# A change to a kernel

A Trainium2 kernel in Tile. Each change is traced through the code before it is run; then its result is given, and at the end why.

## The inputs

From the reference program:

~~~python
D_MODEL = 1024
BATCH = 1
SEQ = 4096
DEPTH = 1
ATTN_HEADS = 8
ATTN_KV_HEADS = 2
ATTN_HEAD_DIM = 64
Q_PER_KV = ATTN_HEADS // ATTN_KV_HEADS
WINDOW = 128
ATTN_BLOCK = WINDOW
ATTN_WIDTH = ATTN_HEADS * ATTN_HEAD_DIM
KV_WIDTH = ATTN_KV_HEADS * ATTN_HEAD_DIM
HGRN_HEADS = 4
HGRN_KEY_DIM = 128
HGRN_VAL_DIM = 128
HGRN_WIDTH = HGRN_HEADS * HGRN_VAL_DIM
HGRN_KEY_WIDTH = HGRN_HEADS * HGRN_KEY_DIM
HGRN_CHUNK = 32
MIX_WIDTH = ATTN_WIDTH + HGRN_WIDTH
IN_SPLITS = [ATTN_WIDTH, KV_WIDTH, KV_WIDTH, HGRN_KEY_WIDTH, HGRN_KEY_WIDTH, HGRN_WIDTH, HGRN_WIDTH]
IN_WIDTH = sum(IN_SPLITS)
N_GROUPS = 4
EXPERTS_PER_GROUP = 8
N_EXPERTS = N_GROUPS * EXPERTS_PER_GROUP
TOP_K = 2
EXPERT_FF = D_MODEL // 4
NORM_EPS = 1e-6
NEG_INF = -1e30
kernel_name = "hymba_swa_sink_hgrn2_hmoe_layer"
_drawn_inputs = setup_inputs
def setup_inputs(seed: int = 0) -> dict:
    key = jax.random.key(seed)
    ks = jax.random.split(key, 24)
    f32 = jnp.float32
    L, D = DEPTH, D_MODEL
    def nrm(k, shape, scale):
        return jax.random.normal(k, shape, f32) * scale
    return {
        "x": nrm(ks[0], (BATCH, SEQ, D), 1.0),
        "c": nrm(ks[1], (BATCH, D), 1.0),
        "ln1_pre": 1.0 + nrm(ks[2], (L, D), 0.02),
        "ln1_post": 1.0 + nrm(ks[3], (L, D), 0.02),
        "ln2_pre": 1.0 + nrm(ks[4], (L, D), 0.02),
        "ln2_post": 1.0 + nrm(ks[5], (L, D), 0.02),
        "w_ada": nrm(ks[6], (L, D, 6 * D), 0.25 * D ** -0.5),
        "b_ada": nrm(ks[7], (L, 6 * D), 0.01),
        "w_in": nrm(ks[8], (L, D, IN_WIDTH), D ** -0.5),
        "attn_sinks": nrm(ks[9], (L, ATTN_HEADS), 0.5),
        "attn_out_norm": 1.0 + nrm(ks[10], (L, ATTN_WIDTH), 0.02),
        "hgrn_lb": nrm(ks[11], (L + 1, HGRN_KEY_WIDTH), 0.1),
        "hgrn_out_norm": 1.0 + nrm(ks[12], (L, HGRN_WIDTH), 0.02),
        "w_out": nrm(ks[13], (L, MIX_WIDTH, D), MIX_WIDTH ** -0.5),
        "w_router_group": nrm(ks[14], (L, D, N_GROUPS), D ** -0.5),
        "b_router_group": nrm(ks[15], (L, N_GROUPS), 0.01),
        "w_router_expert": nrm(ks[16], (L, D, N_EXPERTS), D ** -0.5),
        "b_router_expert": nrm(ks[17], (L, N_EXPERTS), 0.01),
        "w_exp_gate": nrm(ks[18], (L, N_EXPERTS, D, EXPERT_FF), D ** -0.5),
        "w_exp_up": nrm(ks[19], (L, N_EXPERTS, D, EXPERT_FF), D ** -0.5),
        "w_exp_down": nrm(ks[20], (L, N_EXPERTS, EXPERT_FF, D), EXPERT_FF ** -0.5),
    }
def setup_inputs(seed=0):
    import zlib
    import numpy as np
    out = dict(_drawn_inputs(seed))
    spreads = {}
    factors = {'ln1_pre': 4.386,
     'ln1_post': 5.681,
     'ln2_post': 29.891,
     'attn_sinks': 26.608,
     'attn_out_norm': 5.927,
     'hgrn_lb': 8.0,
     'hgrn_out_norm': 7.603,
     'b_router_group': 8.0,
     'b_router_expert': 5.51}
    for name, (base, spread) in spreads.items():
        noise = np.random.default_rng([zlib.crc32(name.encode()), seed]).standard_normal(out[name].shape)
        drawn = base * np.exp(spread * noise) if base else spread * noise
        out[name] = __import__('jax').numpy.asarray(drawn.astype(out[name].dtype))
    for name, factor in factors.items():
        out[name] = (out[name] * factor).astype(out[name].dtype)
    return out
~~~

## The kernel

This version passes the check below. Parts that the changes do not touch are left out, as marked.

~~~python
import math
from contextlib import ExitStack
import concourse.bass as bass
import concourse.tile as tile
from concourse import mybir
from concourse.masks import make_identity
from concourse._compat import with_exitstack
F32 = mybir.dt.float32
F16 = mybir.dt.float16
FR = mybir.dt.float32r
BF = mybir.dt.bfloat16
I32 = mybir.dt.int32
# ... lines 13 to 19 left out
P = 128
D = 1024
KC = D // P
# ... lines 23 to 191 left out
class Layer:
# ... lines 193 to 235 left out
    def setup(self, ctx):
# ... lines 237 to 245 left out
        self.list_d = d.tile([4 * T, 1], I32, name="list_d")
# ... lines 247 to 249 left out
        cst = self.cst = ctx.enter_context(tc.tile_pool(name="cst", bufs=1))
        self.ident = cst.tile([P, P], F32, name="ident")
        make_identity(nc, self.ident)
        self.mhalf = cst.tile([P, 4], F32, name="mhalf")
        nc.vector.memset(self.mhalf, -0.5)
        self.cum = cst.tile([P, 36], BF, name="cum")
        self.eord = cst.tile([P, 32], I32, name="eord")
        self.place = cst.tile([P, 2, 32], F32, name="place")
        self.pm = cst.tile([32, 32], F32, name="pm")
        self.cap = cst.tile([P, 32], BF, name="cap")
        self.trows = cst.tile([P, 1], I32, name="trows")
        self.spacer = cst.tile([1, 1], F32, name="spacer")
# ... lines 262 to 264 left out
    def pow2floor(self, t):
        ti = t.bitcast(I32)
        self.nc.vector.tensor_scalar(ti, ti, 0x7F800000, None, op0=ALU.bitwise_and)
    def g_ada(self, ip, pools, pm):
# ... lines 269 to 272 left out
        H = 256
# ... lines 274 to 290 left out
        nc.vector.tensor_mul(self.cs, th, cc)
        for c in range(2 * D // H):
# ... lines 293 to 295 left out
            for k in range(KC):
                nc.tensor.matmul(rows[-1][:, c % 2], self.cs[:, k:k + 1], was[c][:, k],
# ... lines 298 to 334 left out
    def g_split(self, w16h):
        nc, isw = self.nc, self.isw
        for k in range(KC):
# ... lines 338 to 353 left out
            for c in (1, 0):
                v = slice(1024 * c, 1024 * c + 1024)
# ... lines 356 to 377 left out
    def feat(self, pool, w, hT, c0):
        pj = pool.tile([P, 2 * P], F32, name="ps_j")
        for k in range(KC):
            for i, (u, v) in enumerate(((0, 0), (0, 1), (1, 0))):
                self.nc.tensor.matmul(pj, w[:, k, u, c0:c0 + P], hT[:, k, v],
# ... lines 383 to 386 left out
    def tok(self, pool, w, hT, t, c0, n):
        pj = pool.tile([P, n], F32, name="ps_j")
        for k in range(KC):
            for i, (u, v) in enumerate(((0, 0), (0, 1), (1, 0))):
                self.nc.tensor.matmul(pj, hT[:, k, v, t * P:(t + 1) * P], w[:, k, u, c0:c0 + n],
                                      start=(k == 0 and i == 0), stop=(k == KC - 1 and i == 2))
            yield 0
        self.pj = pj
    def g_side(self, mp, pool, w16a):
        nc, a = self.nc, self.a
        wav = a["w_ada"][0].rearrange("(p k) n -> p k n", k=KC)
        ones = mp.tile([P, P], F32, name="m_ones", bufs=1)
        nc.vector.memset(ones, 1.0)
        H = 256
        mods = [(i, m, gain, c) for i, (m, gain) in
                enumerate(((2, "ln1_post"), (4, "ln2_pre"), (3, None), (5, "ln2_post"))) for c in range(D // H)]
        src = [a["w_in"][0, k * P:(k + 1) * P, 256 * i:256 * i + 256] for k in range(KC) for i in range(3)]
        src += [wav[:, k, m * D + c * H:m * D + c * H + H] for i, m, gain, c in mods for k in range(KC)]
        loaded = []
        def load():
            if len(loaded) < len(src):
                w = mp.tile([P, H], F32, name="m_w", bufs=2)
                nc.sync.dma_start(w, src[len(loaded)])
                loaded.append(w)
        load()
        for k in range(KC):
            for i in range(3):
                load()
                w = loaded[3 * k + i]
                yield [w]
                sc = self.sw[:, k:k + 1]
                if i == 2:
                    self.split16(w16a[:, k, 0, 512:], w16a[:, k, 1, 512:], w, sc)
                else:
                    hi, lo = (w16a[:, k, u, 0:512].rearrange("p (j s d) -> p s j d", s=2, d=64)[:, i]
                              for u in range(2))
                    self.split16(hi, lo, w.rearrange("p (j d) -> p j d", d=64), sc)
                yield 3000.0
        for n, (i, m, gain, c) in enumerate(mods):
            c0 = m * D + c * H
            acc = mp.tile([P, H], F32, name="m_acc", bufs=1)
            for k in range(KC):
                load()
                w = loaded[3 * KC + n * KC + k]
                yield [w]
                if k == 0:
                    nc.vector.tensor_scalar_mul(acc, w, self.cs[:, 0:1])
                else:
                    nc.vector.scalar_tensor_tensor(acc, w, self.cs[:, k:k + 1], acc, op0=ALU.mult, op1=ALU.add)
                yield 2500.0
            row = mp.tile([1, 2, H], F32, name="m_row", bufs=1)
            nc.scalar.dma_start(row[:, 0], a["b_ada"][:, c0:c0 + H])
            if gain:
                nc.scalar.dma_start(row[:, 1], a[gain][:, c * H:(c + 1) * H])
            yield
            pm = pool.tile([P, H], F32, name="ps_t")
            nc.tensor.matmul(pm, ones, acc, start=True, stop=True)
            r = mp.tile([1, H], F32, name="m_r", bufs=2)
            nc.vector.tensor_add(r, pm[0:1], row[:, 0])
            if m == 4:
                nc.vector.scalar_tensor_tensor(r, r, 1.0, row[:, 1], op0=ALU.add, op1=ALU.mult)
            elif gain:
                nc.vector.tensor_mul(r, r, row[:, 1])
            yield
            nc.sync.dma_start(self.mod_d[i][:, c * H:(c + 1) * H], r)
            yield 2500.0
    def sweep1(self, w16a):
        tc, nc, a, T = self.tc, self.nc, self.a, self.T
        NB = 2 * P
        NBLK = T // NB
        with ExitStack() as ctx:
            ent = ctx.enter_context
            wp = ent(tc.tile_pool(name="m_w", bufs=1))
            w16 = wp.tile([P, KC, 2, 2048], F16, name="w16h")
            cst = ent(tc.tile_pool(name="m_cst", bufs=1))
            xp = ent(tc.tile_pool(name="m_x", bufs=3))
            hp = ent(tc.tile_pool(name="m_h", bufs=2))
            sm = ent(tc.tile_pool(name="m_sm", bufs=4))
            ps_j = ent(tc.tile_pool(name="ps_j", bufs=3, space=PSUM))
            ps_t = ent(tc.tile_pool(name="ps_t", bufs=2, space=PSUM))
            ps_s = ent(tc.tile_pool(name="ps_s", bufs=2, space=PSUM))
            ps_o = ent(tc.tile_pool(name="ps_o", bufs=1, space=PSUM))
            bA, bB, self.sw, self.isw, self.cs = (cst.tile([P, KC], F32, name=n) for n in ("bA", "bB", "sw", "isw", "cs"))
            self.bA, self.bB = bA, bB
            it = self.it = self.cst.tile([P, 4], F32, name="it")
            itv, ith = self.itv, self.ith = it[:, 0:1], it[:, 2:3]
# ... lines 473 to 479 stand in the diff
            def g_const():
                yield 3000.0
                lbt = cst.tile([P, 2, 4], F32, name="lbt")
                for r in range(2):
# ... lines 484 to 493 stand in the diff
                lw = cst.tile([P, 4, 4], F32, name="lw")
                nc.vector.tensor_max(lw[:, 0], lbt[:, 0], lbt[:, 1])
                yield
                nc.vector.tensor_sub(lw[:, 1], lbt[:, 0], lw[:, 0])
                nc.vector.tensor_sub(lw[:, 2], lbt[:, 1], lw[:, 0])
                yield
                nc.scalar.activation(lw[:, 1:3], lw[:, 1:3], AF.Exp)
                yield
                nc.vector.tensor_add(lw[:, 3], lw[:, 1], lw[:, 2])
                yield
                nc.vector.reciprocal(lw[:, 3], lw[:, 3])
                nc.vector.tensor_mul(lw[:, 0], lw[:, 1], lw[:, 3])
                yield
                nc.vector.tensor_scalar(f1, lw[:, 0], -0.5, 0.5, op0=ALU.mult, op1=ALU.add)
                nc.vector.tensor_add(f0, lw[:, 0], f1)
            st = {}
            xf = a["x"][0]
            def load_x(b):
                for t in range(2):
                    x = xp.tile([P, D], F32, name="x")
                    nc.sync.dma_start(x, xf[(2 * b + t) * P:(2 * b + t + 1) * P, :])
                    st["x", 2 * b + t] = x
            def g_h(b, delay):
                yield delay
                ss = sm.tile([P, 2], F32, name="ssx")
                for t in range(2):
                    yield [st["x", 2 * b + t]]
                    if not t:
                        hT = hp.tile([P, KC, 2, NB], F16, name="hT")
                    nc.scalar.activation(hT[:, 2 * t:2 * t + 2].rearrange("p k u n -> p (k u n)"),
                                         st["x", 2 * b + t], AF.Square, accum_out=ss[:, t:t + 1])
                yield
                r = self.rstd(sm, ss, 2, D, "rx")
                yield
                for t in range(2):
                    x = st["x", 2 * b + t]
                    nc.vector.tensor_scalar_mul(x, x, r[:, t:t + 1])
                    yield
                for kk in range(KC // 2):
                    yield ["ps_t", st["x", 2 * b], st["x", 2 * b + 1]]
                    pt = ps_t.tile([P, 2, NB], F32, name="ps_t")
                    for k2 in range(2):
                        for t in range(2):
                            k = 2 * kk + k2
                            nc.tensor.transpose(pt[:, k2, t * P:(t + 1) * P],
                                                st["x", 2 * b + t][:, k * P:(k + 1) * P], self.ident)
                    while "bound" not in self.ready:
                        yield WAIT
                    hf = hp.tile([P, 2, NB], F32, name="hf", bufs=2)
                    for k2 in range(2):
                        k = 2 * kk + k2
                        nc.vector.tensor_scalar(hf[:, k2], pt[:, k2], bA[:, k:k + 1], bB[:, k:k + 1],
                                                op0=ALU.mult, op1=ALU.add)
                    yield [hf]
                    nc.scalar.activation(hT[:, 2 * kk:2 * kk + 2, 0], hf, AF.Copy)
                    yield
                    nc.gpsimd.tensor_tensor(hT[:, 2 * kk:2 * kk + 2, 1], hf, hT[:, 2 * kk:2 * kk + 2, 0],
                                            op=ALU.subtract)
                    yield [hf]
                st["hT", b] = hT
                yield [hT]
                nc.sync.dma_start(self.hT_d[b], hT)
            def g_in(b):
                while ("hT", b) not in st:
                    yield WAIT
                hT = st["hT", b]
                yield [hT]
                while b >= 2 and ("o", 2 * b - 3) not in st:
                    yield WAIT
                fs = hg.tile([P, 4, NB], F32, name="fs", bufs=2)
                for h in range(4):
                    yield from self.feat(ps_j, w16, hT, 512 + h * P)
                    th = pp.tile([P, NB], F32, name="th")
                    nc.scalar.activation(th, self.pj, AF.Tanh, scale=ith)
                    nc.vector.tensor_scalar(fs[:, h], th, f1[:, h:h + 1], f0[:, h:h + 1],
                                            op0=ALU.mult, op1=ALU.add)
                st["f", b] = fs
                qs = hg.tile([P, 4, NB], F32, name="qs", bufs=2)
                for h in range(4):
                    yield from self.feat(ps_j, w16, hT, h * P)
# ... lines 574 to 584 left out
                    iv = pp.tile([P, 512], F32, name="iv", bufs=3)
                    nc.scalar.activation(iv, self.pj, AF.Copy, scale=itv)
                    st["i", n] = iv
                    yield from self.tok(ps_j, w16, hT, t, 1536, 512)
                    th = pp.tile([P, 512], F32, name="thg")
                    nc.scalar.activation(th, self.pj, AF.Tanh, scale=ith)
                    gv = pp.tile([P, 512], F32, name="gv", bufs=3)
                    nc.vector.tensor_scalar_mul(gv, self.pj, ith)
                    nc.vector.scalar_tensor_tensor(gv, th, 1.0, gv, op0=ALU.add, op1=ALU.mult)
                    st["g", n] = gv
            def t4():
                return hg.tile([P, 4, NB], F32, name="t4", bufs=4)
            def g_hgrn(b):
                while b and ("o", 2 * b - 1) not in st or ("f", b) not in st:
                    yield WAIT
                fs = st["f", b]
                lf = t4()
                yield [fs]
                self.load_act_set(5)
                nc.scalar.activation(lf, fs, AF.Ln)
                self.load_act_set(0)
                yield [lf]
                lff = lf.rearrange("p (c h) n -> p c (h n)", c=2)
                rf = reset.rearrange("p c n -> p (c n)")
                for c in range(2):
                    nc.vector.tensor_tensor_scan(lff[:, c], rf, lff[:, c], 0.0, ALU.mult, ALU.add)
                    yield
                bs = lf.rearrange("p h (s n) -> p (h s) n", n=64)
                dt = t4()
                de = dt.rearrange("p h (s n) -> p (h s) n", n=64)
                nc.vector.tensor_tensor(de, bs, bs[:, :, 31:32].to_broadcast([P, 16, 64]), op=ALU.subtract)
                yield
                ed = t4()
                nc.scalar.activation(ed, dt, AF.Exp)
                nc.scalar.activation(dt, dt, AF.Exp, scale=-1.0)
                be = bs.rearrange("p (x s) n -> p x s n", s=2)
                ar = sm.tile([P, 8, 6], F32, name="ar", bufs=2)
                r0, r1 = be[:, :, 0, 31], be[:, :, 1, 31]
                e0, e1 = be[:, :, 0, 63], be[:, :, 1, 63]
                nc.vector.tensor_copy(ar[:, :, 0], r0)
                nc.vector.tensor_add(ar[:, :, 1], r1, e0)
                nc.vector.tensor_sub(ar[:, :, 3], e1, r1)
                nc.vector.tensor_sub(ar[:, :, 2], e0, r0)
                nc.vector.tensor_add(ar[:, :, 4], ar[:, :, 2], r1)
                nc.vector.tensor_add(ar[:, :, 2], ar[:, :, 2], e1)
                nc.vector.tensor_add(ar[:, :, 5], e0, e1)
                nc.vector.tensor_scalar(fs, fs, -1.0, 1.0, op0=ALU.mult, op1=ALU.add)
                yield [ar]
                nc.scalar.activation(ar, ar, AF.Exp)
                while ("q", b) not in st:
                    yield WAIT
                qs = st["q", b]
                yield [ed, qs]
                nc.vector.tensor_mul(qs, qs, ed)
                yield [dt, qs]
                k4 = fs.rearrange("p h (x s n) -> p (h x) s n", s=2, n=64)
                d4 = dt.rearrange("p h (x s n) -> p (h x) s n", s=2, n=64)
                kh = hg.tile([P, 8, 3, 64], F32, name="kh")
                for s in range(2):
                    nc.vector.tensor_tensor(kh[:, :, 2 * s], k4[:, :, s], d4[:, :, s], op=ALU.mult)
                    yield
                nc.vector.tensor_tensor(kh[:, :, 1], kh[:, :, 0],
                                        ar[:, :, 4:5].to_broadcast([P, 8, 64]), op=ALU.mult)
                yield
                ke = t4().rearrange("p h (x s n) -> p (h x) s n", s=2, n=64)
                qb = t4().rearrange("p h (x s n) -> p (h x) s n", s=2, n=64)
                q4 = qs.rearrange("p h (x s n) -> p (h x) s n", s=2, n=64)
                for s in range(2):
                    nc.vector.tensor_tensor(ke[:, :, s], kh[:, :, 2 * s],
                                            ar[:, :, 2 + s:3 + s].to_broadcast([P, 8, 64]), op=ALU.mult)
                    yield
                    nc.vector.tensor_tensor(qb[:, :, s], q4[:, :, s],
                                            ar[:, :, s:s + 1].to_broadcast([P, 8, 64]), op=ALU.mult)
                    yield
                for t in range(2):
                    n = 2 * b + t
                    while ("i", n) not in st:
                        yield WAIT
                    v = st["i", n]
                    pa = ps_s.tile([P, 4, P], F32, name="ps_s")
# ... lines 665 to 679 stand in the diff
                    for h in range(4):
                        nc.tensor.transpose(pk[:, h], ke[:, 2 * h + t].rearrange("p s n -> p (s n)"), self.ident)
                    keT = hg.tile([P, 4, P], F32, name="keT", bufs=2)
                    self.copy(keT, pk)
                    yield [keT, v]
                    S = st["S"]
                    pS = ps_s.tile([P, 4, P], F32, name="ps_s")
                    for h in range(4):
                        nc.tensor.matmul(pS[:, h], keT[:, h], v[:, h * P:(h + 1) * P], start=True, stop=True)
                    Sn = hg.tile([P, 4, P], F32, name="S", bufs=2)
                    for h in range(4):
                        nc.vector.scalar_tensor_tensor(Sn[:, h], S[:, h], ar[:, 2 * h + t, 5:6], pS[:, h],
                                                       op0=ALU.mult, op1=ALU.add)
                    st["S"] = Sn
                    yield [aT, S]
                    po = ps_o.tile([P, 4, P], F32, name="ps_o")
                    for h in range(4):
                        nc.tensor.matmul(po[:, h], aT[:, h], v[:, h * P:(h + 1) * P], start=True, stop=False)
                        nc.tensor.matmul(po[:, h], qb[:, 2 * h + t], S[:, h], start=False, stop=True)
                    while ("g", n) not in st:
                        yield WAIT
                    gv = st["g", n]
                    o2 = hg.tile([P, 4, P], F32, name="oh", bufs=2)
                    nc.scalar.activation(o2, po, AF.Square)
                    yield [o2, gv]
                    ss = sm.tile([P, 4], F32, name="ssh")
                    nc.vector.tensor_reduce(ss, o2, axis=AX.X, op=ALU.add)
                    o = hg.tile([P, 4, P], F32, name="oh", bufs=2)
                    nc.vector.tensor_tensor(o, po, gv.rearrange("p (h d) -> p h d", h=4), op=ALU.mult)
                    yield [ss]
                    r = self.rstd(sm, ss, 4, P, "rh")
                    yield
                    nc.vector.tensor_tensor(o, o, r.rearrange("p (h o) -> p h o", o=1).to_broadcast([P, 4, P]),
                                            op=ALU.mult)
                    yield
                    nc.sync.dma_start(self.hg_d[n], o.rearrange("p h d -> p (h d)"))
                    st["o", n] = True
            wv = Weave(self.clock)
            with tc.tile_pool(name="i_p", bufs=1) as ip:
                load_x(0)
                for line in (self.g_win(ip), self.g_split(w16), self.g_bound(ip), g_h(0, 0),
                             self.g_ada(ip, (ps_s, ps_j), ps_o.tile([P, 4, P], F32, name="ps_o")[:, 0])):
                    wv.add(line)
                wv.add(g_const())
                wv.finish()
            pp = ent(tc.tile_pool(name="m_p", bufs=2))
            hg = ent(tc.tile_pool(name="m_hg", bufs=1))
            S0 = hg.tile([P, 4, P], F32, name="S", bufs=2)
            nc.vector.memset(S0, 0.0)
            st["S"] = S0
            load_x(1)
            gside = self.g_side(xp, ps_t, w16a)
            def slice_side(k):
                for _, v in zip(range(k), gside):
                    yield v
            for b in range(NBLK):
                if b + 1 < NBLK:
                    wv.add(g_h(b + 1, 8000.0))
                wv.add(slice_side(-(-368 // NBLK)))
                wv.add(g_hgrn(b))
                wv.run(g_in(b))
                if b + 2 < NBLK:
                    load_x(b + 2)
            wv.add(gside)
            wv.finish()
    def sweep2(self, w16a):
        tc, nc, a, T, NT = self.tc, self.nc, self.a, self.T, self.NT
        NB = 2 * P
        NBLK = T // NB
        RB = 4
        batch = [RB * i for i in range(NT // RB)] + [NT - 2, NT]
        c16 = 2.0 ** -19
        with ExitStack() as ctx:
            ent = ctx.enter_context
            cst = ent(tc.tile_pool(name="n_cst", bufs=1))
            wp = ent(tc.tile_pool(name="n_w", bufs=1))
            hp = ent(tc.tile_pool(name="n_h", bufs=2))
            pp = ent(tc.tile_pool(name="n_p", bufs=2))
            at = ent(tc.tile_pool(name="n_at", bufs=1))
            op = ent(tc.tile_pool(name="n_o", bufs=2))
            sm = ent(tc.tile_pool(name="n_sm", bufs=2))
            rt = ent(tc.tile_pool(name="n_rt", bufs=1))
            ps_j = ent(tc.tile_pool(name="ps_j", bufs=3, space=PSUM))
            ps_t = ent(tc.tile_pool(name="ps_t", bufs=2, space=PSUM))
            ps_s = ent(tc.tile_pool(name="ps_s", bufs=2, space=PSUM))
# ... lines 765 to 771 left out
            qsc = cst.tile([P, 2], F32, name="qsc")
            nc.vector.tensor_scalar_mul(qsc[:, 1:2], self.itv, 1.0 / c16)
            nc.vector.scalar_tensor_tensor(qsc[:, 0:1], qsc[:, 1:2], 0.125, qsc[:, 1:2], op0=ALU.mult, op1=ALU.mult)
            slope = cst.tile([P, 8], F32, name="slope")
            for h in range(8):
                nc.vector.memset(slope[:, h:h + 1], -(2.0 ** -(h + 1)))
            big = cst.tile([P, 2], F32, name="big")
# ... lines 779 to 781 left out
            distm = cst.tile([P, 2 * P], F32, name="distm")
            dist = op.tile([P, 2 * P], F32, name="ym", bufs=3)
            far = op.tile([P, 2 * P], F32, name="ym", bufs=3)
            nc.gpsimd.iota(dist, pattern=[[-1, 2 * P]], base=P, channel_multiplier=1,
# ... lines 786 to 788 left out
            nc.vector.tensor_scalar(far, dist, float(P), big[:, 0:1], op0=ALU.is_ge, op1=ALU.mult)
            nc.vector.tensor_add(distm, distm, far)
            sinkb = cst.tile([P, 8], F32, name="sinkb")
            nc.scalar.dma_start(sinkb, self.bcast(a["attn_sinks"], 8))
            jp = op.tile([P, P], I32, name="ym", bufs=3)
            nc.gpsimd.iota(jp, pattern=[[1, P]], base=0, channel_multiplier=-1)
            before = cst.tile([P, P], BF, name="before")
            nc.vector.tensor_scalar(before, jp, 0.0, None, op0=ALU.is_gt)
            ones = cst.tile([P, P], BF, name="ones")
            nc.vector.memset(ones, 1.0)
            down = cst.tile([P, 8], F32, name="down")
            nc.gpsimd.iota(down, pattern=[[-1, 8]], base=8, channel_multiplier=0, allow_small_or_imprecise_dtypes=True)
            idi = cst.tile([P, NT], I32, name="idi")
            nc.gpsimd.iota(idi, pattern=[[P, NT]], base=0, channel_multiplier=1)
# ... lines 803 to 808 left out
            filli = op.tile([P, T // 32], I32, name="ym", bufs=3)
# ... lines 810 to 815 left out
            br = cst.tile([P, 36], F32, name="br")
            nc.scalar.dma_start(br[:, 0:4], self.bcast(a["b_router_group"], 4))
            nc.scalar.dma_start(br[:, 4:36], self.bcast(a["b_router_expert"], 32))
            G1, A2, B2 = (cst.tile([P, D], F32, name=f"mod{i}") for i in range(3))
            for i, t in enumerate((G1, A2, B2)):
                nc.scalar.dma_start(t, self.mod_d[i].to_broadcast([P, D]))
# ... lines 822 to 824 left out
            rs = cst.tile([P, 8], F32, name="rs")
# ... lines 826 to 836 left out
            wr16 = cst.tile([P, KC, 2, 36], F16, name="wr16")
            self.split16(wr16[:, :, 0], wr16[:, :, 1], wr, rs[:, 6:7])
            gn = cst.tile([P, KC], F32, name="gn")
# ... lines 840 to 872 left out
            def g_attn(n):
# ... lines 874 to 883 left out
                for jj in range(2):
                    ps = [ps_s.tile([P, 2, 2 * P], F32, name="ps_s") for _ in range(2)]
                    for j2 in range(2):
                        for g in range(2):
                            r = slice(64 * g, 64 * g + 64)
# ... lines 889 to 939 left out
                def pv(g):
# ... lines 941 to 950 left out
                    nc.vector.tensor_tensor(o, o, den[:, 1, 4 * g:4 * g + 4].rearrange("p (h o) -> p h o", o=1)
                                            .to_broadcast([P, 4, 64]), op=ALU.mult)
# ... lines 953 to 1063 left out
            def g_route(m):
# ... lines 1065 to 1069 left out
                def bc(v, n):
                    return v.rearrange("p (b o) -> p b o", o=1).to_broadcast([P, B, n])
                def first(dst, s, v, vmax, n, fi):
                    d = down[:, 8 - n:][:, None, :].to_broadcast([P, B, n])
# ... lines 1074 to 1098 left out
                nc.vector.tensor_tensor(et, lg[:, :, 4:36].rearrange("p b (g e) -> p b e g", g=4),
                                        g1[:, :, None, :].to_broadcast([P, B, 8, 4]), op=ALU.mult)
# ... lines 1101 to 1116 left out
                for c in range(2):
                    nc.vector.tensor_tensor(oh[:, c].rearrange("p b (g e) -> p b g e", g=4),
                                            g1.rearrange("p b (g o) -> p b g o", o=1).to_broadcast([P, B, 4, 8]),
                                            o8[:, c][:, :, None, :].to_broadcast([P, B, 4, 8]), op=ALU.mult)
# ... lines 1121 to 1127 left out
                nc.tensor.matmul(pr, ones, cum[:, None, :].to_broadcast([P, B, 36]), start=False, stop=B == 1)
                for j in range(B - 1):
                    nc.tensor.matmul(pr[:, j + 1:], ones, mm[:, j:j + 1].to_broadcast([P, B - 1 - j, 36]),
# ... lines 1131 to 1134 left out
                cs = rt.tile([P, 36], BF, name="cs")
                with nc.allow_low_precision("small integers"):
                    nc.vector.tensor_reduce(cs, mm.rearrange("p b e -> p e b"), axis=AX.X, op=ALU.add)
# ... lines 1138 to 1153 left out
                sl = rt.tile([P, 3, RB], I32, name="sl", bufs=2)[:, :, :B]
# ... lines 1155 to 1166 left out
                nc.vector.tensor_add(cum, cum, cs)
# ... lines 1168 to 1182 left out
            def g_order():
# ... lines 1184 to 1196 left out
                ei, ef = cut(32, 2, I32), cut(32, 2)
                nc.gpsimd.iota(ei[:, 0:1], pattern=[[0, 1]], base=0, channel_multiplier=1)
                col, g32 = cut(32, 32), cut(32, 32)
                nc.gpsimd.iota(col, pattern=[[1, 32]], base=0, channel_multiplier=0,
                               allow_small_or_imprecise_dtypes=True)
                nc.gpsimd.iota(g32.rearrange("p (g e) -> p g e", e=8), pattern=[[1, 4], [0, 8]], base=0,
                               channel_multiplier=0, allow_small_or_imprecise_dtypes=True)
# ... lines 1204 to 1236 left out
                nc.vector.tensor_copy(ew, ef[:, 0:1].to_broadcast([32, P]))
                yield free
                pm4 = cut(32, P)
                nc.vector.tensor_copy(pm4.rearrange("p (r j) -> p r j", j=4),
                                      pm.rearrange("p (r o) -> p r o", o=1).to_broadcast([32, 32, 4]))
# ... lines 1242 to 1246 left out
                pi, pj = cut(P, 1, I32), cut(P, 1)
                nc.gpsimd.iota(pi, pattern=[[0, 1]], base=0, channel_multiplier=1)
# ... lines 1249 to 1269 left out
            nc.vector.tensor_copy(w, counts().to_broadcast([32, P]))
# ... lines 1271 to 1275 left out
    def order(self, cp, rp, rps):
# ... lines 1277 to 1283 left out
        oi = rp.tile([P, 32], I32, name="oi")
# ... lines 1285 to 1290 left out
        self.nover = cp.tile([P, 1], I32, name="nover")
# ... lines 1292 to 1304 left out
        self.tokid = cp.tile([P, P], I32, name="tok")
        nc.vector.tensor_scalar_min(self.tokid, pt[:, 0], float(T - 1))
        yield
        self.yrow = cp.tile([P, P], I32, name="yrow")
        nc.vector.tensor_tensor(self.yrow.rearrange("p (g n) -> p g n", g=4),
                                pt[:, 1].rearrange("p (g n) -> p g n", g=4),
                                gbase[:, 0:4].rearrange("p (g o) -> p g o", o=1).to_broadcast([P, 4, 32]),
# ... lines 1312 to 1314 left out
    def over(self, rp):
        nc, T, oc, eid = self.nc, self.T, self.oc, self.place[:, 0]
        pi = rp.tile([P, 1], I32, name="pi")
        nc.gpsimd.iota(pi, pattern=[[0, 1]], base=0, channel_multiplier=1)
# ... lines 1319 to 1331 left out
        nc.vector.tensor_tensor(o2[:, 2].rearrange("p (g e) -> p g e", g=4),
                                oh.rearrange("p (g e) -> p g e", g=4),
                                self.gbase[:, 0:4].rearrange("p (g o) -> p g o", o=1).to_broadcast([P, 4, 8]),
# ... lines 1335 to 1339 left out
    def list_rows(self, cp, rp):
# ... lines 1341 to 1343 left out
        nc.gpsimd.iota(q, pattern=[[P, NT]], base=0, channel_multiplier=1,
# ... lines 1345 to 1347 left out
        gi = rp.tile([P, 4], I32, name="gi")
# ... lines 1349 to 1359 left out
        for i in range(3):
            t = rp.tile([P, NT], F32, name="tq")
            nc.vector.tensor_scalar(t, q, gbase[:, i + 1:i + 2], step[:, i:i + 1], op0=ALU.is_ge, op1=ALU.mult)
# ... lines 1363 to 1365 left out
        self.lrow = cp.tile([P, NT], I32, name="lrow")
        nc.vector.tensor_copy(self.lrow, row)
    def experts(self):
# ... lines 1369 to 1373 left out
        with ExitStack() as ctx:
# ... lines 1375 to 1393 left out
            nc.scalar.dma_start(G2, self.mod_d[3].to_broadcast([P, D]))
# ... lines 1395 to 1485 left out
            with tc.For_i(0, n_over, 1) as it:
                pidx = self.over(rp)
                of = fp.tile([P, 3], F32, name="of")
                nc.sync.dma_start(of, self.over_d[bass.ds(it, 1), :].to_broadcast([P, 3]))
                oi = fp.tile([P, 4], I32, name="oi")
# ... lines 1491 to 1613 left out
            ti = cp.tile([P, NT], I32, name="ti")
# ... lines 1615 to 1661 left out
def kernel_body(ctx, tc, *args):
# ... lines 1663 to 1667 left out
    with tc.tile_pool(name="wa", bufs=1) as wpa:
# ... lines 1669 to 1695 left out
~~~

## The check

Each version is built for the chip and then run in the instruction-level simulator with its race detector on. The run must end, and the outputs must be finite and agree with the reference within bounds. A version can fail by a data race, a semaphore race, a deadlock, NaN or inf, wrong values, a read of memory that it has not written, or a refusal by the build. The simulator fills memory that was never written with NaN and refuses most reads of bytes that still belong to an earlier tile. Tile gives a tile its slot at its first write; tiles of one tag take their slots in the order in which the code first writes them, while other ready work may be reordered; a deadlock over slots is found when the kernel is built.

## Change 1, to the kernel above

~~~diff
--- before.py
+++ after.py
@@ -473,7 +473,7 @@
             self.bnd = cst.tile([P, 2, KC], F32, name="bnd")
             self.ready, self.rows = set(), {}
             reset = cst.tile([P, 8, 64], F32, name="reset")
-            mask = cst.tile([P, 4, 32], I32, name="mask")
+            mask = cst.tile([P, 2, 64], I32, name="mask")
             aTb = [cst.tile([P, 4, P], F32, name=f"aT{i}") for i in range(2)]
             f0 = cst.tile([P, 4], F32, name="f0")
             f1 = cst.tile([P, 4], F32, name="f1")
@@ -484,10 +484,10 @@
                     nc.scalar.dma_start(lbt[:, r], a["hgrn_lb"][r].rearrange("(h p) -> p h", p=P))
                 nc.vector.memset(reset, 1.0)
                 nc.vector.memset(reset[:, :, 0:1], 0.0)
-                ji = cst.tile([P, 32], I32, name="ji")
-                nc.gpsimd.iota(ji, pattern=[[1, 32]], base=0, channel_multiplier=-1)
-                for i in range(4):
-                    nc.vector.tensor_scalar(mask[:, i], ji, -32.0 * i, None, op0=ALU.is_ge)
+                ji = cst.tile([P, 64], I32, name="ji")
+                nc.gpsimd.iota(ji, pattern=[[1, 64]], base=0, channel_multiplier=-1)
+                for s in range(2):
+                    nc.vector.tensor_scalar(mask[:, s], ji, -64.0 * s, None, op0=ALU.is_ge)
                 for t in aTb:
                     nc.vector.memset(t, 0.0)
                 yield 20000.0
@@ -665,15 +665,14 @@
                     for h in range(4):
                         x = 2 * h + t
                         kx = kh[:, x].rearrange("p s n -> p (s n)")
-                        for i in range(4):
-                            m, c0 = 32 * (i + 1), 64 * (i // 2)
-                            nc.tensor.matmul(pa[0:m, h, 32 * i:32 * i + 32], kx[:, c0:c0 + m],
-                                             q4[:, x, i // 2, 32 * (i % 2):32 * (i % 2) + 32],
+                        for s in range(2):
+                            m = 64 * (s + 1)
+                            nc.tensor.matmul(pa[0:m, h, 64 * s:64 * s + 64], kx[:, 64 * s:64 * s + m], q4[:, x, s],
                                              start=True, stop=True)
                     aT = aTb[t]
-                    for i in range(4):
-                        m, cs = 32 * (i + 1), slice(32 * i, 32 * i + 32)
-                        nc.vector.copy_predicated(aT[0:m, :, cs], mask[0:m, i][:, None, :].to_broadcast([m, 4, 32]),
+                    for s in range(2):
+                        m, cs = 64 * (s + 1), slice(64 * s, 64 * s + 64)
+                        nc.vector.copy_predicated(aT[0:m, :, cs], mask[0:m, s][:, None, :].to_broadcast([m, 4, 64]),
                                                   pa[0:m, :, cs])
                     yield 0
                     pk = ps_t.tile([P, 4, P], F32, name="ps_t")
~~~

### Trace

1. The diff, hunk by hunk.
   - Hunk 1: `mask` changes from `[P, 4, 32]` I32 to `[P, 2, 64]` I32, in pool `m_cst`.
   - Hunk 2: `ji` goes from 32 to 64 columns. The iota pattern becomes `[[1, 64]]`, and two compares write `mask[:, s]` against `-64.0 * s`.
   - Hunk 3, matmuls: four matmuls per head (32 queries, 32 to 128 keys) become two (64 queries, 64 or 128 keys), into `pa`, tag `ps_s`.
   - Hunk 3, copies: four `copy_predicated` from `pa` into `aT` become two.

2. Space. `mask` keeps 128 int32, or 512 bytes per partition. `ji` grows from 128 to 256 bytes. The growth is small, so it likely fits. The tags and their buffer counts stay the same.

3. Mask values. `ji[p, j] = j - p`. For s=0 the test is `j - p >= 0`, so key p is at or before query j. For s=1 the test is `j - p >= -64`, which is key p at or before query 64 + j. Before, `-32.0 * i` gave key p at or before query 32i + j. At query 40, the old block i=1, j=8 gives p <= 40, and the new s=0, j=40 gives p <= 40. At query 127 both give p <= 127. The accepted set is identical. The compare reads 64 columns, all of which the iota wrote.

4. Key columns. `kh` is `[P, 8, 3, 64]`, and `kx` flattens the last two dims to 192 columns. New s=0: m=64, columns 0:64, which is segment 0. New s=1: m=128, columns 64:192, which is segments 1 and 2. The old i=3 used columns 64:192 and old i=1 used 0:64. Segments 0 and 2 come from `kh[:, :, 2 * s]` and segment 1 from `kh[:, :, 1]`, all written before the `t` loop. The key references agree with the old ones.

5. Query operand. `q4[:, x, s]` is `[128, 64]`, dense, from `qs`. `x = 2 * h + t` runs from 0 to 7, inside the `(h x)` dim of size 8. The contraction is over 128 partitions on both sides, and the output is 64 or 128 partitions by 64 columns. The shapes are legal.

6. PSUM coverage. `pa` is 4 × 128 × 4 = 2048 bytes per partition, one bank. For each h the writes are `[0:64, h, 0:64]` and `[0:128, h, 64:128]`. The reads are `pa[0:64, :, 0:64]` and `pa[0:128, :, 64:128]`. Every byte read was written, and partitions 64:128 of columns 0:64 are neither written nor read.

7. Accumulation bits. Each matmul has `start=True, stop=True`. The Trainium skill's PSUM page states that `first_mm` clears the has_written bits of the whole bank on the written quadrants and leaves the data. No later matmul adds to these columns, so clearing the bits loses nothing.

8. Ordering. The PE writes `pa` and VectorE reads it. Both are instructions that Tile tracks, so the semaphores are generated. `copy_predicated` has `pa` as its PSUM data input and `mask` in SBUF as its other input, so only one tensor input is in PSUM. Both SBUF and PSUM operands start at partition 0. No ordering or operand fault appears.

9. Persistence of `aT`. `aTb` is memset to 0 once, and accepted positions are overwritten on each trip. By step 3 the accepted positions match the old ones, so rejected positions hold 0 for ever. Whatever `pa` holds there does not reach `aT`.

10. What is in the newly computed, rejected positions? The old i=0 paired keys 0..31 with queries 0..31, and the old i=1 paired keys 0..63 with queries 32..63. The new s=0 also pairs keys 32..63 with queries 0..31. Let b be the scan of `lf`, a falling sum of ln f, restarted every 64. `dt` is b minus its entry at 31. The query carries exp(b_i - b_31), and the key carries exp(b_31 - b_j) through `scale=-1.0`. The product is exp(b_i - b_j), which exceeds 1 when j is after i.

11. How far does this reach? In the old code the worst anti-causal pairs were (i=0, j=31) and (i=32, j=63), 31 steps each. In the new code the worst is (i=0, j=63), 63 steps. The same doubling holds in the second half, where old i=2 used m=96 and so left out keys 96..127 for queries 64..95, while s=1 now takes all 128.

12. Size of a step. `f = f1 * th + f0` with f1 = 0.5 - 0.5·lb and f0 = lb + f1, so f = lb + (1 - lb)·sigmoid(z). lb is a softmax over two rows of `hgrn_lb`, each of standard deviation 0.1 × 8 = 0.8, so the logit has deviation about 1.13. Over 512 channels the lowest logit is near -3.4, giving lb near 0.03 and ln f as low as -3.5. `ln1_pre` is scaled by 4.386, so z has deviation near 4.4 (the lines scaling it are partly left out, taken as undoing the fp16 scaling).

13. Sum for such a channel. For negative z, ln f averages about -2.4; for positive z about -0.16. The mean is about -1.28 per token, deviation about 1.27. Over 31 steps: mean near -40, deviation near 7, so even four deviations give about e^68, finite in fp32 (limit near e^88.7). Over 63 steps: mean near -81, deviation near 10. One block in five or so of that channel passes e^88, and there are 64 blocks of 64 tokens, with several other low-lb channels.

14. Do the operands themselves overflow? Each factor spans at most 32 steps, as in the old code, so `kh` and `qs` stay finite. The product is formed inside the fp32 matmul, so `pa` receives inf or NaN there. These positions are in the range that `copy_predicated` reads.

15. Does it reach an output? By step 9 the predicate drops those positions, so `aT` and `po` should stay finite and correct. The failure is then inf or NaN on the way: written by the PE and read by VectorE. Whether the simulator stops on a non-finite intermediate is not settled by the printed code, and the Trainium skill does not say.

16. Remaining places: `pk`, `pS`, `po` and their waits are untouched, and `ps_s` still takes `pa` then `pS` per trip.

17. Weighing. Indices, coverage, mask and ordering hold. The one fault found is the 63-step exponent range in discarded score entries, which these inputs very probably push past fp32; the 32-column split had kept it to 31 steps. The forecast is a non-finite value on the way, with a pass if only the outputs are examined, since the predicate drops the bad entries.

Verdict before the run: it produces NaN or inf (chance of passing: 36 in 100).

### Result

The version produced NaN or inf.

~~~text
NonfiniteError: ps_s_4460 has 8 nonfinite elements, 0.0244140625%
~~~

## Trying a fix

Steps 10 to 14 found it. The 8 elements at 0.0244140625% make 32768, or 128 × 4 × 64: the `s=1` read of `pa`, where queries 64..95 meet keys 96..127. The repair restores 32-query matmuls and fills the skipped blocks with zeros, so both 64-column copies stay.

~~~diff
--- before.py
+++ after.py
@@ -663,10 +663,12 @@
                     v = st["i", n]
                     pa = ps_s.tile([P, 4, P], F32, name="ps_s")
+                    nc.vector.memset(pa, 0.0)
                     for h in range(4):
                         x = 2 * h + t
                         kx = kh[:, x].rearrange("p s n -> p (s n)")
-                        for s in range(2):
-                            m = 64 * (s + 1)
-                            nc.tensor.matmul(pa[0:m, h, 64 * s:64 * s + 64], kx[:, 64 * s:64 * s + m], q4[:, x, s],
+                        for i in range(4):
+                            m, c0 = 32 * (i + 1), 64 * (i // 2)
+                            nc.tensor.matmul(pa[0:m, h, 32 * i:32 * i + 32], kx[:, c0:c0 + m],
+                                             q4[:, x, i // 2, 32 * (i % 2):32 * (i % 2) + 32],
                                              start=True, stop=True)
                     aT = aTb[t]
~~~

No product spans more than 31 anti-causal steps, as in the passing kernel, and the blocks the matmuls skip read as zero under a false predicate. Each matmul starts with `start=True`, so it overwrites the zeros whatever the written-bits hold. The new risk is VectorE writing `pa` before TensorE: one more wait and an earlier claim on a `ps_s` slot, in unchanged tag order. No tile grows. A pass is very likely. Chance of passing: 91 in 100.

The patched version passed the check.

The pass bears out that the overflow came from the added anti-causal pairs; the patched version was not run on a chip. The patch cures it and keeps the 64-column mask and two copies. It gives up the halved matmul count, back to 16 per trip, and adds a `memset` that VectorE finishes before TensorE writes `pa`. That the 8 elements lay in the `s=1` read is inferred from the size. No other printed place needs the same repair.

## Why change 1 failed

The rule, from code and message: a score that the mask discards must still be finite, because the checker examines what is read. Before the change the 32-column blocks protected these lines: no key more than 31 steps after its query was scored.

The mask accepts only causal pairs and `aT` keeps its zeros elsewhere, so by the code even the failing version would likely give right outputs on a chip; that was not run.

The trace in hindsight. Steps 10 and 11 decided it, and they hold. Recounted for step 13, 63 × 1.28 is about 81 with deviation 1.27 × √63, about 10, against a limit near 88.7; 31 steps give about 40 and 7. The tokens are treated as independent there.

The scaling of z in step 12 rested on left-out lines. Step 15 left open whether a discarded intermediate stops the run; the message settles that it does. Step 14's choice between inf and NaN stays open, since the message says only nonfinite. The 31-step span is likely safe for these inputs, but it is not a hard bound: with ln f at -3.5 on every step, 31 steps would give about 108, above 88.7.

To carry over. When a masked score matmul with split exponential factors is merged into larger blocks, bound the exponent over the pairs that the mask rejects as well; here that span grew from 31 to 63 steps and the check examines the PSUM values read.
